# A change to a kernel

A Trainium2 kernel in raw Bass. Each change is traced through the code before it is run; then its result is given, and at the end why.

## The inputs

From the reference program:

~~~python
D_MODEL = 2048
BATCH = 1
SEQ = 256
DEPTH = 1
CHUNK = 64
N_BRANCH = 4
BRANCH_WIDTH = D_MODEL // 2
POOL_WIDTH = BRANCH_WIDTH
POOL_WINDOWS = (2, 4, 8, 16)
POOL_GROUP = POOL_WIDTH // len(POOL_WINDOWS)
SSD_INNER = BRANCH_WIDTH
SSD_HEADDIM = 64
SSD_HEADS = SSD_INNER // SSD_HEADDIM
SSD_STATE = 128
SSD_GROUPS = 4
SSD_HPG = SSD_HEADS // SSD_GROUPS
SSD_CONV = 4
SSD_CONV_DIM = SSD_INNER + 2 * SSD_GROUPS * SSD_STATE
SSD_NORM_GROUPS = SSD_GROUPS
HGRN_KDIM = 128
HGRN_HEADS = BRANCH_WIDTH // HGRN_KDIM
HGRN_VDIM = BRANCH_WIDTH // HGRN_HEADS
HGRN_KEY_WIDTH = HGRN_HEADS * HGRN_KDIM
HGRN_VAL_WIDTH = HGRN_HEADS * HGRN_VDIM
MEM_TOKENS = 256
MEM_HEADS = 4
MEM_WIDTH = BRANCH_WIDTH
MEM_HEAD_DIM = MEM_WIDTH // MEM_HEADS
IN_SPLITS = (POOL_WIDTH, SSD_INNER, SSD_CONV_DIM, SSD_HEADS,
             HGRN_KEY_WIDTH, HGRN_KEY_WIDTH, HGRN_VAL_WIDTH, HGRN_VAL_WIDTH,
             MEM_WIDTH, N_BRANCH * D_MODEL)
IN_COLS = sum(IN_SPLITS)
N_EXPERTS = 64
~~~

## The kernel

This version passes the check below. Parts that the changes do not touch are left out, as marked.

~~~python
import concourse.bass as bass
from concourse import mybir
from concourse.alu_op_type import AluOpType as ALU
f32 = mybir.dt.float32
f32r = mybir.dt.float32r
i32 = mybir.dt.int32
u8 = mybir.dt.uint8
ACT = mybir.ActivationFunctionType
AX = mybir.AxisListType
P = 128
D = 2048
S = 256
TT = S // P
KT = D // P
PARTS = 4
UK, UC = 8, 256
HALVES = 9
QMEM, POOL, FGT, QRY, XS, BC, OGATE, VAL, ZG = range(HALVES)
UP = 2 * HALVES
DBLK = D // UC
UM = 12
N_X = 4
N_KV = 16
N_P0 = N_X + N_KV
N_M0 = N_P0 + PARTS * UP
N_O0 = N_M0 + DBLK * UM
N_S0 = N_O0 + 2 * DBLK
N_D0 = N_S0 + 4
N_UNITS = N_D0 + 2
START = 1
RAW, SPLIT = 3, 2
E = 64
TOPK, GROUPS, TOPG = 8, 8, 4
PAIRS = E // 2
CAP = 64
ROUTED_SCALE = 2.5
MASK_SCORE = -1e4
FE = 256
ALPHA = 2.0 ** 0.25
EPS = 1e-5
LEVELS = 9
NP = 28
def build_trunk(nc, units, params, hnorm, wdt, dtb, alog, poolm, poolw, xtok, lnp, wrt, rbias, wgu, wd, out):
    base = 16512
    def at(name, kb, shape, dt=f32):
        return nc.alloc_sbuf_tensor_at(name, shape, dt, offset=base + int(kb * 1024))
    xhi = at("xhi", 0, [P, KT, S], f32r)
    xlo = at("xlo", 16, [P, KT, S], f32r)
# ... lines 49 to 54 left out
    before = at("before", 89.5, [P, P])
# ... lines 56 to 70 left out
    def tmp(name, shape, dt=f32, start=144):
        n = 1
        for d in shape[1:]:
            n *= d
        t = at(name, start + tok[0], shape, dt)
        tok[0] += (n * 4 + 31) // 32 * 32 / 1024
        assert start + tok[0] <= 207.8, (name, tok[0])
        return t
# ... lines 79 to 113 left out
    N_CONST = 14
# ... lines 115 to 119 left out
    macc = at("macc", 200, [P, 2 * S])
    mtmp = at("mtmp", 202, [P, 2 * S])
    htok = at("h", 144, [P, TT, D])
    lng = [at("ln1_gain", 176, [P, D]), at("ln2_gain", 64, [P, D])]
    lnb = [at("ln1_bias", 184, [P, D]), at("ln2_bias", 72, [P, D])]
    bns = at("bns", 204, [P, TT, 4, 6])
    bna = at("bna", 204.25, [P, TT, 2])
    bnr = at("bnr", 204.5, [P, TT, 4])
    wrt_raw = at("wrt_raw", 192, [P, KT, E])
    wrt_st = at("wrt_stacked", 196, [P, KT, 2 * E], f32r)
    stack_id = at("stack_id", 120, [P, E])
    rsum = at("rsum", 120.5, [P, S])
    sth = at("sth", 112, [P, 2 * S])
    sact = at("sact", 114, [P, 2 * S])
    shi = at("shi", 116, [P, 2, S], f32r)
    slo = at("slo", 118, [P, 2, S], f32r)
    EE = [P, TT, E]
    score, choice, masked, repl, sel, wsel, rtmp = (at(f"router{j}", 121.5 + j * 0.5, EE) for j in range(7))
    gmax = at("gmax", 125, [P, TT, GROUPS, 8])
    gsum = at("gsum", 125.5, [P, TT, GROUPS])
    gcmp = at("gcmp", 125.75, [P, TT, GROUPS, GROUPS])
    gcmp2 = at("gcmp2", 126.25, [P, TT, GROUPS, GROUPS])
    gmask = at("gmask", 126.75, [P, TT, GROUPS])
    gpen = at("gpen", 127, [P, TT, GROUPS])
    top8 = at("top8", 127.25, [P, TT, 8])
    wsum = at("wsum", 127.5, [P, TT, 2])
    rbias_t = at("router_bias", 95.25, [P, E])
    glt = at("group_before", 95, [P, GROUPS, GROUPS])
    acc = at("acc", 128, [P, TT, D])
    EP = E + 4
    rank = at("rank", 205.5, [P, TT, EP])
    wgt = at("wgt", 206.25, [P, TT, EP])
    slots = at("slots", 94.75, [P, CAP])
    rounds = at("rounds", 207.25, [P, 1], i32)
    rcnt = at("rcnt", 207.3125, [P, 4])
    wgu_t = [at("wgu0", 96, [P, 4, 4, 2 * FE]), at("wgu1", 0, [P, 4, 4, 2 * FE])]
    wd_t = [at("wd0", 160, [P, 2, D]), at("wd1", 176, [P, 2, D])]
    xg = at("xg", 32, [P, KT, 2 * CAP])
    ye = at("ye", 40, [P, D])
    pick = at("pick", 56, [P, TT, 2, CAP])
    pickw = at("pickw", 57, [P, TT, 2, CAP])
    pickT = at("pickT", 58, [P, TT, P])
    eth = at("eth", 59, [P, FE])
    eact = at("eact", 60, [P, FE])
    eactT = at("eactT", 61, [P, 2, P])
    bank = [nc.alloc_psum_tensor(f"bank{b}", [P, 512], f32) for b in range(8)]
    def sem(name):
        return nc.alloc_semaphore(name)
    raw_full = [sem(f"raw_full{s}") for s in range(RAW)]
    hi_done, lo_done, unit_used = sem("hi_done"), sem("lo_done"), sem("unit_used")
# ... lines 170 to 172 left out
    NH = 8
    def cnt(i, per, k):
        return i * per + k
    def half_count(p, h):
        return p * UP + (N_KV + 2 * h)
    def dense(pe, n, u, out_bank, act_hi, act_lo, kofs, first, last, tokens_stationary):
        hi, lo = whi[u % SPLIT], wlo[u % SPLIT]
        pe.wait_ge(lo_done, n + 1)
        m = None
        for t in range(2):
            for k in range(UK):
                wh, wl = (w[:, k * UC:(k + 1) * UC] for w in (hi, lo))
                xh, xl = act_hi[:, kofs + k, :], act_lo[:, kofs + k, :]
                for j, (w, x) in enumerate(((wh, xh), (wh, xl), (wl, xh))):
                    if tokens_stationary:
                        lhsT, rhs = x[:, t * P:(t + 1) * P], w
                    else:
                        lhsT, rhs = w[:, t * P:(t + 1) * P], x
                    m = nc.tensor.matmul(out_bank[:, t * UC:(t + 1) * UC], lhsT, rhs,
                                         start=first and t == 0 and k == 0 and j == 0,
                                         stop=last and k == UK - 1 and j == 2, skip_group_check=True)
        m.then_inc(unit_used, 1)
        return m
    def split_hi(act, n, u, dst=None):
        act.wait_ge(raw_full[u % RAW], (n // RAW + 1) * 16 if isinstance(n, int) else n)
        return nc.scalar.activation(whi[u % SPLIT][:, :] if dst is None else dst, raw[u % RAW][:, :], ACT.Copy)
# ... lines 199 to 207 left out
    og = {n: sem("out_" + n) for n in
         "x_in res_ok ln_in stats_ok sd_ok nrm_ok scaled_ok tr_ps hi_ok lo_ok ln_ch w_in whi_ok wlo_ok".split()}
    rt = {n: sem("router_" + n) for n in "ps sum_ok lg_ps exp_ok sel_ok rk_ps ch rounds_ok ready".split()}
    sh = {n: sem("shared_" + n) for n in "th_ok a_ok hi_ok lo_ok acc_ok ch dps".split()}
    ex = {n: sem("expert_" + n) for n in
         "gu_free pick_ok pickw_ok ga_ps xg_act xg_dve gu_ps th_ok a_ok ch at_ps at_ok pt_ps pt_ok y_ps y_ok "
         "sc_ps acc_ok zero round_end out_ok g2".split()}
    gu_full = [sem(f"expert_gu_full{c}") for c in range(4)]
    d_full = [sem(f"expert_d_full{c}") for c in range(2)]
    VC = 35
    def unit_wait(i, per, b, u):
        assert (b + u) % RAW == (b + u) % RAW and per % RAW == 0
        return (i * (per // RAW) + (b + u) // RAW + 1) * 16
# ... lines 221 to 223 left out
    def _(sp):
        for u in range(RAW):
            sp.dma_start(raw[u][:, :], units[u]).then_inc(raw_full[u], 16)
        sp.dma_start(wdt_raw[:, :], wdt).then_inc(dt_in, 16)
        sp.dma_start(par[:, :, :], params).then_inc(par_in, 16)
        sp.dma_start(hnw[:, 0:1], hnorm).then_inc(par_in, 16)
        sp.dma_start(dtbias[:, :], dtb).then_inc(par_in, 16)
        sp.dma_start(aneg[:, :], alog).then_inc(par_in, 16)
        with sp.Fori(1, N_UNITS // RAW) as r:
            for u in range(RAW):
                sp.wait_ge(hi_done, r * RAW + (u + 1 - RAW))
                sp.wait_ge(lo_done, r * RAW + (u + 1 - RAW))
                sp.dma_start(raw[u][:, :], units[r * RAW + u]).then_inc(raw_full[u], 16)
        def load_pair(it, pair):
            for c in range(4):
                for j in range(2):
                    sp.wait_ge(ex["gu_free"], it * 4 + (c + 1))
                    sp.dma_start(wgu_t[j][:, c, :, :], wgu[pair * 2 + j, c]).then_inc(gu_full[c], 16)
            for c in range(2):
                for j in range(2):
                    sp.wait_ge(ex["y_ps"], it * 4 + START)
                    sp.dma_start(wd_t[j][:, c, :], wd[pair * 2 + j, c]).then_inc(d_full[c], 16)
        with sp.Fori(0, PAIRS) as pair:
            load_pair(pair, pair)
        sp.wait_ge(rt["rounds_ok"], 1)
        n_rounds = sp.value_load(rounds[0:1, 0:1], min_val=1, max_val=4)
        with sp.If(n_rounds > 1):
            with sp.Fori(1, n_rounds) as b:
                with sp.Fori(0, PAIRS) as pair:
                    load_pair(b * PAIRS + pair, pair)
        for t in range(TT):
            sp.wait_ge(og["scaled_ok"], TT + t + 1)
            sp.dma_start(out[t * P:(t + 1) * P, :], acc[:, t, :]).then_inc(ex["out_ok"], 16)
        sp.wait_ge(ex["out_ok"], 16 * TT)
    started = [s[n] for n in "cv_ok cx_ps dec_ps dp_ps gs_ok kk_ok o_ps oss_ps p_ok pt_ps sc_ps vh_ok x_ok x_ps y1_ok "
                             "y_ps yh_ok yp_ps ys_ok yss_ps".split()]
    started += [mg[n] for n in "block_ok gate_ok mul_ok".split()] + [og["res_ok"]]
    started += [ex[n] for n in "a_ok acc_ok at_ps ga_ps pt_ok pt_ps xg_act xg_dve y_ok y_ps".split()]
    @block.gpsimd
    def _(pool):
        for one in started:
            pool.sem_inc(one, START)
        chain = [0]
        def link(ins):
            chain[0] += 1
            ins.then_inc(const_ok, 1)
            pool.wait_ge(const_ok, chain[0])
        link(nc.gpsimd.memset(ones[:, :], 1.0))
        link(nc.gpsimd.memset(ident[:, :], 0.0))
        link(nc.gpsimd.memset(quart[:, :, :], 0.25))
        link(nc.gpsimd.affine_select(out=ident[:, :], in_=ident[:, :], compare_op=ALU.not_equal, fill=1.0, base=0,
                                     pattern=[[-1, P]], channel_multiplier=1))
        link(nc.gpsimd.affine_select(out=later[:, :], in_=ones[:, :], compare_op=ALU.is_gt, fill=0.0, base=0,
                                     pattern=[[-1, P]], channel_multiplier=1))
        link(nc.gpsimd.affine_select(out=upto[:, :], in_=ones[:, :], compare_op=ALU.is_ge, fill=0.0, base=0,
                                     pattern=[[1, P]], channel_multiplier=-1))
        link(nc.gpsimd.affine_select(out=before[:, :], in_=ones[:, :], compare_op=ALU.is_gt, fill=0.0, base=0,
                                     pattern=[[1, P]], channel_multiplier=-1))
        for b in (0, 2):
            link(nc.gpsimd.affine_select(out=quart[:, b, :], in_=quart[:, b, :], compare_op=ALU.is_ge, fill=0.0,
                                         base=0, pattern=[[1, P]], channel_multiplier=-1))
        link(nc.gpsimd.iota(xi[:, 0:P], [[1, P]], base=0, channel_multiplier=0))
        link(nc.gpsimd.iota(xi[:, P:2 * P], [[0, P]], base=0, channel_multiplier=1))
        link(nc.gpsimd.iota(slots[:, :], [[1, CAP]], base=0, channel_multiplier=0, allow_small_or_imprecise_dtypes=True))
        link(nc.gpsimd.memset(glt[:, :, :], 1.0))
        link(nc.gpsimd.affine_select(out=glt[:, :, :], in_=glt[:, :, :], compare_op=ALU.is_gt, fill=0.0, base=0,
                                     pattern=[[1, GROUPS], [-1, GROUPS]], channel_multiplier=0))
        assert chain[0] == N_CONST
        with pool.Fori(0, PARTS) as p:
            pool.wait_ge(s["cx_ps"], p + START)
            pool.wait_ge(mem_read, NH)
            pool.wait_ge(unit_used, 2 * NH)
            nc.gpsimd.tensor_copy(vm[:, :, :], vmem[:, :, bass.ts(p, UC)]).then_inc(s["vm_ok"], 1)
        for n in range(4):
            if n == 0:
                pool.wait_ge(s["yp_ok"], 2 * PARTS)
                pool.wait_ge(s["sc_ps"], PARTS + START)
                pool.wait_ge(s["vm_ok"], PARTS)
            if n == 1:
                pool.wait_ge(s["ys_ok"], 2 * PARTS + START)
                pool.wait_ge(s["yh_ok"], PARTS + START)
                pool.wait_ge(s["cx_ok"], PARTS)
                pool.wait_ge(s["yss_ps"], PARTS + START)
            nc.gpsimd.tensor_copy(yhi[n][:, :, :], yT[:, n, :, :]).then_inc(mg["y_hi"], 1)
            pool.wait_ge(mg["y_hi"], n + 1)
            nc.gpsimd.tensor_tensor(ylo[n][:, :, :], yT[:, n, :, :], yhi[n][:, :, :].bitcast(f32), ALU.subtract)\
                .then_inc(mg["y_lo"], 1)
        pool.dma_start(rbias_t[:, :], rbias.partition_broadcast(P)).then_inc(og["w_in"], 16)
        pool.wait_ge(mg["block_ok"], DBLK + START)
        pool.wait_ge(unit_used, N_O0 - N_X)
        for t in range(TT):
            pool.dma_start(htok[:, t, :], xtok[t * P:(t + 1) * P, :]).then_inc(og["x_in"], 16)
        pool.dma_start(wrt_raw[:, :, :], wrt).then_inc(og["w_in"], 16)
        pool.dma_start(lng[0][:, :], lnp[0].partition_broadcast(P)).then_inc(og["ln_in"], 16)
        pool.dma_start(lnb[0][:, :], lnp[1].partition_broadcast(P)).then_inc(og["ln_in"], 16)
        pool.wait_ge(unit_used, N_UNITS - N_X)
        pool.dma_start(lng[1][:, :], lnp[2].partition_broadcast(P)).then_inc(ex["g2"], 16)
        pool.dma_start(lnb[1][:, :], lnp[3].partition_broadcast(P)).then_inc(ex["g2"], 16)
    @block.tensor
    def _(pe):
        pe.wait_ge(lo_done, N_X)
        pe.wait_ge(const_ok, N_CONST)
        pe.wait_ge(dt_w, 2)
# ... lines 327 to 364 left out
            def mm(o, a, b, start=True, stop=True, **kw):
                return nc.tensor.matmul(o, a, b, start=start, stop=stop, **kw)
# ... lines 367 to 512 left out
        def out_half(i, c, u0):
            for j in range(2):
                if j == 1:
                    pe.wait_ge(mg["block_ok"], DBLK + START)
                dense(pe, i + (N_O0 + u0 + j), N_O0 + u0 + j, bank[u0 // 2 % 3], ghi, glo, UK * j, j == 0, j == 1, True)
# ... lines 518 to 528 left out
        for k2 in range(KT // 2):
# ... lines 530 to 534 left out
            for j in range(2):
                for t in range(TT):
                    k = 2 * k2 + j
                    mi = nc.tensor.transpose(b[:, j * S + t * P:j * S + (t + 1) * P], htok[:, t, k * P:(k + 1) * P], ident[:, :])
            mi.then_inc(og["tr_ps"], 1)
        pe.wait_ge(og["lo_ok"], KT // 2)
        pe.wait_ge(og["wlo_ok"], 1)
        for k in range(KT):
            for j, xx in enumerate((xhi, xlo)):
                mi = nc.tensor.matmul(bank[7][:, 0:S], wrt_st[:, k, :], xx[:, k, :], start=k == 0 and j == 0,
                                      stop=k == KT - 1 and j == 1)
        mi.then_inc(rt["ps"], 1)
        for c in range(2):
            for j in range(2):
                n = N_S0 + 2 * c + j
                dense(pe, n, n, bank[c], xhi, xlo, UK * j, j == 0, j == 1, False)
            if c == 0:
                pe.wait_ge(rt["sum_ok"], 1)
                for t in range(TT):
                    mi = nc.tensor.matmul(bank[7][:, S + t * E:S + (t + 1) * E], rsum[:, t * P:(t + 1) * P], stack_id[:, :],
                                          start=True, stop=True)
                mi.then_inc(rt["lg_ps"], 1)
        pe.wait_ge(rt["sel_ok"], 1)
        nc.tensor.matmul(bank[7][:, 0:E], before[:, :], sel[:, 0, :], start=True, stop=True)
# ... lines 559 to 563 left out
        for j in range(2):
            n = N_D0 + j
            pe.wait_ge(lo_done, n + 1)
            for t in range(TT):
                for c in range(2):
# ... lines 569 to 572 left out
                    for f in range(2):
                        sl = slice(f * 1024 + c * 512, f * 1024 + (c + 1) * 512)
                        for jj, (a, w) in enumerate(((shi, whi), (slo, whi), (shi, wlo))):
                            mi = nc.tensor.matmul(b[:, :], a[:, f, t * P:(t + 1) * P], w[n % SPLIT][:, sl],
                                                  start=f == 0 and jj == 0, stop=f == 1 and jj == 2)
                    mi.then_inc(sh["dps"], 1)
        pe.wait_ge(sh["dps"], 8)
        pe.sem_inc(unit_used, 2)
        pe.wait_ge(rt["rounds_ok"], 1)
        pe.sem_inc(ex["gu_free"], 4)
        pe.wait_ge(sh["acc_ok"], 8)
        n_rounds = pe.value_load(rounds[0:1, 0:1], min_val=1, max_val=4)
        with pe.Fori(0, n_rounds) as b:
            def gather(g):
                pe.wait_ge(ex["pick_ok"], b * (PAIRS + 2) + (g + 1))
                for k4 in range(4):
                    pe.wait_ge(ex[("xg_act", "xg_dve")[k4 % 2]], b * (2 * PAIRS + 2) + (g * 2 + k4 // 2) + START)
                    for k in range(4):
                        for t in range(TT):
                            mi = nc.tensor.matmul(bank[k4 % 2][:, k * P:(k + 1) * P],
                                                  htok[:, t, (4 * k4 + k) * P:(4 * k4 + k + 1) * P],
                                                  pick[:, t, :, :].rearrange("p j s -> p (j s)"),
                                                  start=t == 0, stop=t == TT - 1)
                    mi.then_inc(ex["ga_ps"], 1)
            def scatter(i):
                for t in range(TT):
                    for c in range(4):
                        pe.wait_ge(ex["acc_ok"], b * (8 * PAIRS + 8) + i * 8 + max(0, 4 * t + c - 1) + START)
                        nc.tensor.matmul(bank[6 + c % 2][:, :], pickT[:, t, :], ye[:, c * 512:(c + 1) * 512],
                                         start=True, stop=True).then_inc(ex["sc_ps"], 1)
            pe.wait_ge(ex["zero"], b * 2 + 2)
            gather(0)
            with pe.Fori(0, PAIRS) as pair:
                it = b * PAIRS + pair
                pe.wait_ge(ex["xg_act"], b * (2 * PAIRS + 2) + (pair * 2 + 2) + START)
                pe.wait_ge(ex["xg_dve"], b * (2 * PAIRS + 2) + (pair * 2 + 2) + START)
                pe.wait_ge(ex["a_ok"], it + START)
                for c in range(4):
# ... lines 611 to 616 left out
                gather(pair + 1)
                pe.wait_ge(ex["a_ok"], it + 1 + START)
                pe.wait_ge(ex["pt_ok"], it + START)
                for f in range(2):
                    mi = nc.tensor.transpose(bank[2][:, f * P:(f + 1) * P], eact[:, f * P:(f + 1) * P], ident[:, :])
                mi.then_inc(ex["at_ps"], 1)
                pe.wait_ge(ex["y_ok"], it * 4 + START)
                scatter(pair)
                pe.wait_ge(ex["pickw_ok"], it + 1)
                pe.wait_ge(ex["at_ok"], it + 1)
                for t in range(TT):
                    mi = nc.tensor.transpose(bank[2][:, S + t * P:S + (t + 1) * P],
                                             pickw[:, t, :, :].rearrange("p j s -> p (j s)"), ident[:, :])
                mi.then_inc(ex["pt_ps"], 1)
                for c in range(4):
                    pe.wait_ge(ex["y_ok"], it * 4 + max(0, c - 1) + START)
                    for f in range(2):
                        pe.wait_ge(d_full[f], it * 32 + 32)
                        for j in range(2):
                            mi = nc.tensor.matmul(bank[4 + c % 2][CAP * j:CAP * j + CAP, :], eactT[:, f, CAP * j:CAP * j + CAP],
                                                  wd_t[j][:, f, c * 512:(c + 1) * 512], start=f == 0, stop=f == 1)
                    mi.then_inc(ex["y_ps"], 1)
            pe.wait_ge(ex["y_ok"], b * (4 * PAIRS) + 4 * PAIRS + START)
            pe.wait_ge(ex["pt_ok"], b * PAIRS + PAIRS + START)
            scatter(PAIRS)
    @block.scalar
    def _(act):
# ... lines 644 to 650 left out
        def hi(n, u, count):
            act.wait_ge(raw_full[u % RAW], count)
            act.wait_ge(unit_used, n - N_X - SPLIT + 1)
            nc.scalar.activation(whi[u % SPLIT][:, :], raw[u % RAW][:, :], ACT.Copy).then_inc(hi_done, 1)
        def hi_first(n):
            act.wait_ge(raw_full[n % RAW], (n // RAW + 1) * 16)
            nc.scalar.activation(whi[n % SPLIT][:, :], raw[n % RAW][:, :], ACT.Copy).then_inc(hi_done, 1)
# ... lines 658 to 681 left out
            def b3(b):
                return bank[b][:, :].rearrange("p (t c) -> p t c", t=2)
# ... lines 684 to 779 left out
                    g = (3, 5, 8, 11).index(u)
                    nc.scalar.activation(sig[:, g, :], bank[2 * g][:, :], ACT.Tanh, scale=0.5)\
                        .then_inc(mg["gate_ok"], 1)
        with act.Fori(0, 2) as r:
            for u in range(4, 10):
                hi(r * 6 + (N_O0 + u), N_O0 + u, unit_wait(r, 6, N_O0, u))
        def norm_part(k):
            for t in range(TT):
                act.wait_ge(og["stats_ok"], k * TT + t + 1)
                nc.scalar.activation(bnr[:, t, 1:2], bnr[:, t, 0:1], ACT.Sqrt).then_inc(og["sd_ok"], 1)
            for t in range(TT):
                v = (htok, acc)[k][:, t, :]
                act.wait_ge(og["ln_ch"], k * TT + t + 1)
                nc.scalar.activation(v, v, ACT.Identity, scale=bnr[:, t, 2:3], bias=bnr[:, t, 3:4]).then_inc(og["nrm_ok"], 1)
        act.wait_ge(og["w_in"], 32)
        nc.scalar.activation(wrt_st[:, :, 0:E], wrt_raw[:, :, :], ACT.Copy).then_inc(og["whi_ok"], 1)
        norm_part(0)
        for k2 in range(KT // 2):
            act.wait_ge(og["tr_ps"], k2 + 1)
            nc.scalar.activation(xhi[:, 2 * k2:2 * k2 + 2, :], bank[3 + k2 % 4][:, :].rearrange("p (k t) -> p k t", k=2),
                                 ACT.Copy).then_inc(og["hi_ok"], 1)
        for n in (N_S0, N_S0 + 1):
            hi(n, n, (n // RAW + 1) * 16)
        act.wait_ge(rt["ps"], 1)
        nc.scalar.activation(rsum[:, :], bank[7][:, 0:S], ACT.Copy).then_inc(rt["sum_ok"], 1)
        for n in (N_S0 + 2, N_S0 + 3):
            hi(n, n, (n // RAW + 1) * 16)
# ... lines 807 to 813 left out
        act.wait_ge(sh["a_ok"], 1)
        nc.scalar.activation(shi[:, :, :], sact[:, :].rearrange("p (c t) -> p c t", c=2), ACT.Copy).then_inc(sh["hi_ok"], 1)
        act.wait_ge(rt["rounds_ok"], 1)
        n_rounds = act.value_load(rounds[0:1, 0:1], min_val=1, max_val=4)
        with act.Fori(0, n_rounds) as b:
            def gathered(g, gu):
                act.wait_ge(ex["gu_free"], gu * 4 + 4)
                for k4 in (0, 2):
                    act.wait_ge(ex["ga_ps"], b * (4 * PAIRS + 4) + (g * 4 + k4 + 1) + START)
                    nc.scalar.activation(xg[:, 4 * k4:4 * k4 + 4, :], bank[0][:, :].rearrange("p (k s) -> p k s", k=4),
                                         ACT.Copy).then_inc(ex["xg_act"], 1)
            gathered(0, b * PAIRS)
            with act.Fori(0, PAIRS) as pair:
                it = b * PAIRS + pair
                act.wait_ge(ex["gu_free"], it * 4 + 8)
                nc.scalar.activation(eth[:, :], bank[3][:, 0:FE], ACT.Tanh, scale=0.5).then_inc(ex["th_ok"], 1)
                gathered(pair + 1, it + 1)
                act.wait_ge(ex["at_ps"], it + 1 + START)
                act.wait_ge(ex["y_ps"], it * 4 + START)
                nc.scalar.activation(eactT[:, :, :], bank[2][:, 0:S].rearrange("p (f s) -> p f s", f=2), ACT.Copy)\
                    .then_inc(ex["at_ok"], 1)
                act.wait_ge(ex["pt_ps"], it + 1 + START)
                act.wait_ge(ex["sc_ps"], b * (8 * PAIRS + 8) + (pair * 8 + 8))
                nc.scalar.activation(pickT[:, :, :], bank[2][:, S:2 * S].rearrange("p (t s) -> p t s", t=TT), ACT.Copy)\
                    .then_inc(ex["pt_ok"], 1)
                for c in range(4):
                    act.wait_ge(ex["y_ps"], it * 4 + (c + 1) + START)
                    nc.scalar.activation(ye[:, c * 512:(c + 1) * 512], bank[4 + c % 2][:, :], ACT.Copy)\
                        .then_inc(ex["y_ok"], 1)
        norm_part(1)
    @block.vector
    def _(dve):
        V = nc.vector
        def lo(u, n, dst=None, src_hi=None):
            dve.wait_ge(hi_done, n + 1)
            V.tensor_tensor(wlo[u % SPLIT][:, :], raw[u % RAW][:, :], whi[u % SPLIT][:, :].bitcast(f32),
                            ALU.subtract).then_inc(lo_done, 1)
# ... lines 851 to 862 left out
        def link(ins):
            chain[0] += 1
            ins.then_inc(dt_chain, 1)
            dve.wait_ge(dt_chain, chain[0])
# ... lines 867 to 920 left out
            def step(ins):
                c[0] += 1
                ins.then_inc(s["vch"], 1)
                dve.wait_ge(s["vch"], cnt(p, VC, c[0]))
            def b3(b):
                return bank[b][:, :].rearrange("p (t c) -> p t c", t=2)
            def par_of(j):
                return prm[:, j:j + 1]
            def conv(i):
                step(V.tensor_scalar(cv[:, i, :], up[:, i, 3:3 + S], par_of(4 * i + 3), par_of(16 + i), ALU.mult, ALU.add))
                for j in range(2, -1, -1):
                    ins = V.scalar_tensor_tensor(cv[:, i, :], up[:, i, j:j + S], par_of(4 * i + j), cv[:, i, :],
                                                 ALU.mult, ALU.add)
                    if j > 0 or i % 2 == 0:
                        step(ins)
                    else:
                        ins.then_inc(s["cv_ok"], 1)
                        dve.wait_ge(s["cv_ok"], cnt(p, 2, 1 + i // 2) + START)
            def lev_step(ins, k):
                ins.then_inc(s["lev_ok"], 1)
                dve.wait_ge(s["lev_ok"], cnt(p, 17, k))
# ... lines 942 to 966 left out
            def flat(t):
                return t[:, :, :].rearrange("p a b -> p (a b)")
# ... lines 969 to 1077 left out
            def mstep(ins):
                c[0] += 1
                ins.then_inc(mg["ch"], 1)
                dve.wait_ge(mg["ch"], b * 5 + c[0])
# ... lines 1082 to 1104 left out
        def residual(cnt_used, cols, k):
            dve.wait_ge(unit_used, cnt_used)
            hs = htok[:, :, cols]
            V.scalar_tensor_tensor(hs, hs, ALPHA, bank[k % 3][:, :].rearrange("p (t c) -> p t c", t=TT), ALU.mult,
                                   ALU.add).then_inc(og["res_ok"], 1)
# ... lines 1110 to 1120 left out
        def lstep(ins):
            lch[0] += 1
            ins.then_inc(rt["ch"], 1)
            dve.wait_ge(rt["ch"], lch[0])
# ... lines 1125 to 1138 left out
        def norm_scale(k):
            src = (htok, acc)[k]
            for t in range(TT):
                dve.wait_ge(og["nrm_ok"], k * TT + t + 1)
                lstep(V.tensor_tensor(src[:, t, :], src[:, t, :], lng[k][:, :], ALU.mult))
                V.tensor_tensor(src[:, t, :], src[:, t, :], lnb[k][:, :], ALU.add).then_inc(og["scaled_ok"], 1)
# ... lines 1145 to 1151 left out
        for k2 in range(KT // 2):
            dve.wait_ge(og["hi_ok"], k2 + 1)
            sl = slice(2 * k2, 2 * k2 + 2)
            V.tensor_tensor(xlo[:, sl, :], bank[3 + k2 % 4][:, :].rearrange("p (k t) -> p k t", k=2),
                            xhi[:, sl, :].bitcast(f32), ALU.subtract).then_inc(og["lo_ok"], 1)
        for n in (N_S0, N_S0 + 1):
            lo(n, n)
        dve.wait_ge(og["scaled_ok"], TT)
        lstep(V.tensor_scalar(acc[:, :, :], htok[:, :, :], ALPHA, None, ALU.mult))
        for n in (N_S0 + 2, N_S0 + 3):
            lo(n, n)
        dve.wait_ge(og["w_in"], 32)
        dve.wait_ge(rt["exp_ok"], 1)
        lstep(V.tensor_scalar(score[:, :, :], score[:, :, :], 1.0, None, ALU.add))
        lstep(V.reciprocal(score[:, :, :], score[:, :, :]))
# ... lines 1167 to 1195 left out
        V.scalar_tensor_tensor(sact[:, :], sact[:, :], 0.5, bank[1][:, :], ALU.mult, ALU.mult).then_inc(sh["a_ok"], 1)
# ... lines 1197 to 1213 left out
        lstep(V.tensor_scalar(rcnt[:, 2:3], rcnt[:, 0:1], float(2 * CAP), rcnt[:, 1:2], ALU.is_gt, ALU.add))
        lstep(V.tensor_scalar(rcnt[:, 3:4], rcnt[:, 0:1], float(3 * CAP), rcnt[:, 2:3], ALU.is_gt, ALU.add))
        V.tensor_scalar(rounds[:, 0:1], rcnt[:, 3:4], 1.0, None, ALU.add).then_inc(rt["rounds_ok"], 1)
        for i in range(8):
            j, t, cc = i // 4, i // 2 % 2, i % 2
            dve.wait_ge(sh["dps"], i + 1)
            a = acc[:, t, j * 1024 + cc * 512:j * 1024 + (cc + 1) * 512]
            V.tensor_tensor(a, a, bank[2 + i % 5][:, :], ALU.add).then_inc(sh["acc_ok"], 1)
        dve.wait_ge(sh["acc_ok"], 8)
        dve.wait_ge(rt["rounds_ok"], 1)
        dve.wait_ge(unit_used, N_UNITS - N_X)
        n_rounds = dve.value_load(rounds[0:1, 0:1], min_val=1, max_val=4)
        with dve.Fori(0, n_rounds) as b:
            PK = PAIRS + 2
            def choose(g):
                r = rank[:, :, bass.ds(g * 2, 2)].unsqueeze(3).broadcast_to([P, TT, 2, CAP])
                sl = slots[:, :].unsqueeze(1).unsqueeze(1).broadcast_to([P, TT, 2, CAP])
                V.tensor_tensor(pick[:, :, :, :], sl, r, ALU.is_equal).then_inc(ex["pick_ok"], 1)
            def gathered(g, used):
                dve.wait_ge(ex["gu_free"], used * 4 + 4)
                for k4 in (1, 3):
                    dve.wait_ge(ex["ga_ps"], b * (4 * PAIRS + 4) + (g * 4 + k4 + 1) + START)
                    V.tensor_copy(xg[:, 4 * k4:4 * k4 + 4, :], bank[1][:, :].rearrange("p (k s) -> p k s", k=4))\
                        .then_inc(ex["xg_dve"], 1)
            def add_out(i):
                for t in range(TT):
                    for c in range(4):
                        dve.wait_ge(ex["sc_ps"], b * (8 * PAIRS + 8) + (i * 8 + 4 * t + c + 1))
                        a = acc[:, t, c * 512:(c + 1) * 512]
                        V.tensor_tensor(a, a, bank[6 + c % 2][:, :], ALU.add).then_inc(ex["acc_ok"], 1)
            V.memset(ye[:, :], 0.0).then_inc(ex["zero"], 1)
            V.memset(pickT[:, :, :], 0.0).then_inc(ex["zero"], 1)
            dve.wait_ge(ex["ga_ps"], b * (4 * PAIRS + 4) + START)
            choose(0)
            gathered(0, b * PAIRS)
            choose(1)
            with dve.Fori(0, PAIRS) as pair:
# ... lines 1251 to 1253 left out
                V.scalar_tensor_tensor(eact[:, :], eth[:, :], 1.0, bank[3][:, 0:FE], ALU.add, ALU.mult).then_inc(ex["ch"], 1)
# ... lines 1255 to 1262 left out
                V.tensor_tensor(pickw[:, :, :, :], pickw[:, :, :, :],
                                wgt[:, :, bass.ds(pair * 2, 2)].unsqueeze(3).broadcast_to([P, TT, 2, CAP]), ALU.mult)\
                    .then_inc(ex["pickw_ok"], 1)
                gathered(pair + 1, it + 1)
                choose(pair + 2)
                dve.wait_ge(ex["acc_ok"], b * (8 * PAIRS + 8) + pair * 8 + START)
                add_out(pair)
            dve.wait_ge(ex["acc_ok"], b * (8 * PAIRS + 8) + 8 * PAIRS + START)
            add_out(PAIRS)
            dve.wait_ge(ex["pick_ok"], b * PK + PK)
            dve.wait_ge(ex["pickw_ok"], b * PAIRS + PAIRS)
            dve.wait_ge(ex["sc_ps"], b * (8 * PAIRS + 8) + (8 * PAIRS + 8))
            V.tensor_scalar(rank[:, :, :], rank[:, :, :], float(CAP), None, ALU.subtract).then_inc(ex["round_end"], 1)
            dve.wait_ge(ex["round_end"], b * (PAIRS + 1) + (PAIRS + 1))
            dve.wait_ge(ex["acc_ok"], b * (8 * PAIRS + 8) + (8 * PAIRS + 8) + START)
# ... lines 1278 to 1281 left out
def _unit(w):
    return w.reshape(UK, P, UC).transpose(1, 0, 2).reshape(P, UK * UC)
def _columns(w):
    return [_unit(w[k:k + UK * P]) for k in range(0, w.shape[0], UK * P)]
def kernel(**inputs):
# ... lines 1287 to 1291 left out
    W = PARTS * UC
# ... lines 1293 to 1332 left out
    def tiles(w):
        return w.reshape(-1, P, w.shape[-1]).transpose(1, 0, 2)
    gate_up = np.concatenate([v["w_exp_gate"][0], v["w_exp_up"][0]], axis=2)
    arrays = {
# ... lines 1337 to 1340 left out
        "dtb": np.broadcast_to(np.tile(v["dt_bias"][0], TT), (P, TT * 16)),
        "alog": np.broadcast_to(np.tile(v["a_log"][0], TT), (P, TT * 16)),
# ... lines 1343 to 1353 left out
    handles = [nc.dram_tensor(k, a.shape, mybir.dt.from_np(a.dtype), kind="ExternalInput").ap() for k, a in arrays.items()]
    out = nc.dram_tensor("out", (S, D), f32, kind="ExternalOutput").ap()
# ... lines 1356 to 1359 left out
~~~

## The check

Each version is built for the chip and then run in the instruction-level simulator with its race detector on. The run must end, and the outputs must be finite and agree with the reference within bounds. A version can fail by a data race, a semaphore race, a deadlock, NaN or inf, wrong values, a read of memory that it has not written, or a refusal by the build. The simulator fills memory that was never written with NaN and refuses most reads of bytes that still belong to an earlier tile. The race detector takes semaphore waits and drains, with what follows from them, as order. Queue order serves between TensorE's matmuls and transposes, except in the row-tile case below; on another engine it does not order a compute instruction's write after an earlier compute instruction's read, whatever the distance. It also counts as data races, when nothing orders them, two engines on one PSUM bank and 32-partition quadrant, reads included; two matmuls from different row tiles of one tiling mode into one bank and quadrant; and two Pool instructions in which different Q7 cores both read or both write the same 16 partitions, the cores being counted from each operand's start partition. A wait on an engine's compute instruction covers its earlier compute instructions. Most reads of SBUF or PSUM bytes last written under another tensor's name are refused, padding included.

## Change 1, to the kernel above

~~~diff
--- before.py
+++ after.py
@@ -120,29 +120,31 @@
     macc = at("macc", 200, [P, 2 * S])
     mtmp = at("mtmp", 202, [P, 2 * S])
     htok = at("h", 144, [P, TT, D])
-    lng = [at("ln1_gain", 176, [P, D]), at("ln2_gain", 64, [P, D])]
-    lnb = [at("ln1_bias", 184, [P, D]), at("ln2_bias", 72, [P, D])]
+    lng = [at("ln1_gain", 96, [P, D]), at("ln2_gain", 64, [P, D])]
+    lnb = [at("ln1_bias", 104, [P, D]), at("ln2_bias", 72, [P, D])]
     bns = at("bns", 204, [P, TT, 4, 6])
     bna = at("bna", 204.25, [P, TT, 2])
     bnr = at("bnr", 204.5, [P, TT, 4])
     wrt_raw = at("wrt_raw", 192, [P, KT, E])
     wrt_st = at("wrt_stacked", 196, [P, KT, 2 * E], f32r)
-    stack_id = at("stack_id", 120, [P, E])
-    rsum = at("rsum", 120.5, [P, S])
-    sth = at("sth", 112, [P, 2 * S])
-    sact = at("sact", 114, [P, 2 * S])
-    shi = at("shi", 116, [P, 2, S], f32r)
-    slo = at("slo", 118, [P, 2, S], f32r)
+    hhi = at("hhi", 112, [P, KT, S], f32r)
+    hlo = at("hlo", 128, [P, KT, S], f32r)
+    stack_id = at("stack_id", 95.5, [P, E])
+    rsum = at("rsum", 104.5, [P, S])
+    sth = at("sth", 96, [P, 2 * S])
+    sact = at("sact", 98, [P, 2 * S])
+    shi = at("shi", 100, [P, 2, S], f32r)
+    slo = at("slo", 102, [P, 2, S], f32r)
     EE = [P, TT, E]
-    score, choice, masked, repl, sel, wsel, rtmp = (at(f"router{j}", 121.5 + j * 0.5, EE) for j in range(7))
-    gmax = at("gmax", 125, [P, TT, GROUPS, 8])
-    gsum = at("gsum", 125.5, [P, TT, GROUPS])
-    gcmp = at("gcmp", 125.75, [P, TT, GROUPS, GROUPS])
-    gcmp2 = at("gcmp2", 126.25, [P, TT, GROUPS, GROUPS])
-    gmask = at("gmask", 126.75, [P, TT, GROUPS])
-    gpen = at("gpen", 127, [P, TT, GROUPS])
-    top8 = at("top8", 127.25, [P, TT, 8])
-    wsum = at("wsum", 127.5, [P, TT, 2])
+    score, choice, masked, repl, sel, wsel, rtmp = (at(f"router{j}", 105.5 + j * 0.5, EE) for j in range(7))
+    gmax = at("gmax", 109, [P, TT, GROUPS, 8])
+    gsum = at("gsum", 109.5, [P, TT, GROUPS])
+    gcmp = at("gcmp", 109.75, [P, TT, GROUPS, GROUPS])
+    gcmp2 = at("gcmp2", 110.25, [P, TT, GROUPS, GROUPS])
+    gmask = at("gmask", 110.75, [P, TT, GROUPS])
+    gpen = at("gpen", 111, [P, TT, GROUPS])
+    top8 = at("top8", 111.25, [P, TT, 8])
+    wsum = at("wsum", 111.5, [P, TT, 2])
     rbias_t = at("router_bias", 95.25, [P, E])
     glt = at("group_before", 95, [P, GROUPS, GROUPS])
     acc = at("acc", 128, [P, TT, D])
@@ -152,13 +154,16 @@
     slots = at("slots", 94.75, [P, CAP])
     rounds = at("rounds", 207.25, [P, 1], i32)
     rcnt = at("rcnt", 207.3125, [P, 4])
-    wgu_t = [at("wgu0", 96, [P, 4, 4, 2 * FE]), at("wgu1", 0, [P, 4, 4, 2 * FE])]
-    wd_t = [at("wd0", 160, [P, 2, D]), at("wd1", 176, [P, 2, D])]
+    wgu_t = [at("wgu0", 0, [P, 4, 4, 2 * FE]), at("wgu1", 160, [P, 4, 4, 2 * FE])]
+    wd_t = [at("wd0", 112, [P, 2, D]), at("wd1", 96, [P, 2, D])]
     xg = at("xg", 32, [P, KT, 2 * CAP])
-    ye = at("ye", 40, [P, D])
+    yehi = at("ye_hi", 40, [P, D], f32r)
+    yelo = at("ye_lo", 48, [P, D], f32r)
     pick = at("pick", 56, [P, TT, 2, CAP])
     pickw = at("pickw", 57, [P, TT, 2, CAP])
-    pickT = at("pickT", 58, [P, TT, P])
+    pickT = at("pickT", 58, [P, TT, P], f32r)
+    pickwT = at("pickwT", 62, [P, TT * P])
+    wslot = at("wslot", 63, [P, 1])
     eth = at("eth", 59, [P, FE])
     eact = at("eact", 60, [P, FE])
     eactT = at("eactT", 61, [P, 2, P])
@@ -210,7 +215,7 @@
     rt = {n: sem("router_" + n) for n in "ps sum_ok lg_ps exp_ok sel_ok rk_ps ch rounds_ok ready".split()}
     sh = {n: sem("shared_" + n) for n in "th_ok a_ok hi_ok lo_ok acc_ok ch dps".split()}
     ex = {n: sem("expert_" + n) for n in
-         "gu_free pick_ok pickw_ok ga_ps xg_act xg_dve gu_ps th_ok a_ok ch at_ps at_ok pt_ps pt_ok y_ps y_ok "
+         "gu_free wslot_ok y_split pick_ok pickw_ok ga_ps xg_act xg_dve gu_ps th_ok a_ok ch at_ps at_ok pt_ps pt_ok y_ps y_ok "
          "sc_ps acc_ok zero round_end out_ok g2".split()}
     gu_full = [sem(f"expert_gu_full{c}") for c in range(4)]
     d_full = [sem(f"expert_d_full{c}") for c in range(2)]
@@ -234,18 +239,22 @@
                 sp.wait_ge(hi_done, r * RAW + (u + 1 - RAW))
                 sp.wait_ge(lo_done, r * RAW + (u + 1 - RAW))
                 sp.dma_start(raw[u][:, :], units[r * RAW + u]).then_inc(raw_full[u], 16)
+        def load_down(pair):
+            for c in range(2):
+                for j in range(2):
+                    sp.dma_start(wd_t[j][:, c, :], wd[pair * 2 + j, c]).then_inc(d_full[c], 16)
         def load_pair(it, pair):
             for c in range(4):
                 for j in range(2):
-                    sp.wait_ge(ex["gu_free"], it * 4 + (c + 1))
+                    sp.wait_ge(ex["gu_free"], it * 4 + (c - 3) + START)
                     sp.dma_start(wgu_t[j][:, c, :, :], wgu[pair * 2 + j, c]).then_inc(gu_full[c], 16)
-            for c in range(2):
-                for j in range(2):
-                    sp.wait_ge(ex["y_ps"], it * 4 + START)
-                    sp.dma_start(wd_t[j][:, c, :], wd[pair * 2 + j, c]).then_inc(d_full[c], 16)
-        with sp.Fori(0, PAIRS) as pair:
+            sp.wait_ge(ex["y_ps"], it * 4 + START)
+            load_down(pair)
+        sp.wait_ge(sh["dps"], 8)
+        sp.wait_ge(rt["rounds_ok"], 1)
+        load_down(0)
+        with sp.Fori(1, PAIRS) as pair:
             load_pair(pair, pair)
-        sp.wait_ge(rt["rounds_ok"], 1)
         n_rounds = sp.value_load(rounds[0:1, 0:1], min_val=1, max_val=4)
         with sp.If(n_rounds > 1):
             with sp.Fori(1, n_rounds) as b:
@@ -258,7 +267,7 @@
     started = [s[n] for n in "cv_ok cx_ps dec_ps dp_ps gs_ok kk_ok o_ps oss_ps p_ok pt_ps sc_ps vh_ok x_ok x_ps y1_ok "
                              "y_ps yh_ok yp_ps ys_ok yss_ps".split()]
     started += [mg[n] for n in "block_ok gate_ok mul_ok".split()] + [og["res_ok"]]
-    started += [ex[n] for n in "a_ok acc_ok at_ps ga_ps pt_ok pt_ps xg_act xg_dve y_ok y_ps".split()]
+    started += [ex[n] for n in "a_ok acc_ok at_ps ga_ps gu_free pt_ok pt_ps xg_act xg_dve y_ok y_ps y_split".split()]
     @block.gpsimd
     def _(pool):
         for one in started:
@@ -316,6 +325,9 @@
         pool.dma_start(wrt_raw[:, :, :], wrt).then_inc(og["w_in"], 16)
         pool.dma_start(lng[0][:, :], lnp[0].partition_broadcast(P)).then_inc(og["ln_in"], 16)
         pool.dma_start(lnb[0][:, :], lnp[1].partition_broadcast(P)).then_inc(og["ln_in"], 16)
+        for c in range(4):
+            for j in range(2):
+                pool.dma_start(wgu_t[j][:, c, :, :], wgu[j, c]).then_inc(gu_full[c], 16)
         pool.wait_ge(unit_used, N_UNITS - N_X)
         pool.dma_start(lng[1][:, :], lnp[2].partition_broadcast(P)).then_inc(ex["g2"], 16)
         pool.dma_start(lnb[1][:, :], lnp[3].partition_broadcast(P)).then_inc(ex["g2"], 16)
@@ -540,14 +552,14 @@
         pe.wait_ge(og["lo_ok"], KT // 2)
         pe.wait_ge(og["wlo_ok"], 1)
         for k in range(KT):
-            for j, xx in enumerate((xhi, xlo)):
+            for j, xx in enumerate((hhi, hlo)):
                 mi = nc.tensor.matmul(bank[7][:, 0:S], wrt_st[:, k, :], xx[:, k, :], start=k == 0 and j == 0,
                                       stop=k == KT - 1 and j == 1)
         mi.then_inc(rt["ps"], 1)
         for c in range(2):
             for j in range(2):
                 n = N_S0 + 2 * c + j
-                dense(pe, n, n, bank[c], xhi, xlo, UK * j, j == 0, j == 1, False)
+                dense(pe, n, n, bank[c], hhi, hlo, UK * j, j == 0, j == 1, False)
             if c == 0:
                 pe.wait_ge(rt["sum_ok"], 1)
                 for t in range(TT):
@@ -579,7 +591,6 @@
         pe.wait_ge(sh["dps"], 8)
         pe.sem_inc(unit_used, 2)
         pe.wait_ge(rt["rounds_ok"], 1)
-        pe.sem_inc(ex["gu_free"], 4)
         pe.wait_ge(sh["acc_ok"], 8)
         n_rounds = pe.value_load(rounds[0:1, 0:1], min_val=1, max_val=4)
         with pe.Fori(0, n_rounds) as b:
@@ -598,9 +609,11 @@
                 for t in range(TT):
                     for c in range(4):
                         pe.wait_ge(ex["acc_ok"], b * (8 * PAIRS + 8) + i * 8 + max(0, 4 * t + c - 1) + START)
-                        nc.tensor.matmul(bank[6 + c % 2][:, :], pickT[:, t, :], ye[:, c * 512:(c + 1) * 512],
-                                         start=True, stop=True).then_inc(ex["sc_ps"], 1)
-            pe.wait_ge(ex["zero"], b * 2 + 2)
+                        for j, y in enumerate((yehi, yelo)):
+                            mi = nc.tensor.matmul(bank[6 + c % 2][:, :], pickT[:, t, :], y[:, c * 512:(c + 1) * 512],
+                                                  start=j == 0, stop=j == 1)
+                        mi.then_inc(ex["sc_ps"], 1)
+            pe.wait_ge(ex["zero"], b * 3 + 3)
             gather(0)
             with pe.Fori(0, PAIRS) as pair:
                 it = b * PAIRS + pair
@@ -620,7 +633,7 @@
                 for f in range(2):
                     mi = nc.tensor.transpose(bank[2][:, f * P:(f + 1) * P], eact[:, f * P:(f + 1) * P], ident[:, :])
                 mi.then_inc(ex["at_ps"], 1)
-                pe.wait_ge(ex["y_ok"], it * 4 + START)
+                pe.wait_ge(ex["y_split"], it * 4 + START)
                 scatter(pair)
                 pe.wait_ge(ex["pickw_ok"], it + 1)
                 pe.wait_ge(ex["at_ok"], it + 1)
@@ -629,14 +642,14 @@
                                              pickw[:, t, :, :].rearrange("p j s -> p (j s)"), ident[:, :])
                 mi.then_inc(ex["pt_ps"], 1)
                 for c in range(4):
-                    pe.wait_ge(ex["y_ok"], it * 4 + max(0, c - 1) + START)
+                    pe.wait_ge(ex["y_split"], it * 4 + max(0, c - 1) + START)
                     for f in range(2):
                         pe.wait_ge(d_full[f], it * 32 + 32)
                         for j in range(2):
                             mi = nc.tensor.matmul(bank[4 + c % 2][CAP * j:CAP * j + CAP, :], eactT[:, f, CAP * j:CAP * j + CAP],
                                                   wd_t[j][:, f, c * 512:(c + 1) * 512], start=f == 0, stop=f == 1)
                     mi.then_inc(ex["y_ps"], 1)
-            pe.wait_ge(ex["y_ok"], b * (4 * PAIRS) + 4 * PAIRS + START)
+            pe.wait_ge(ex["y_split"], b * (4 * PAIRS) + 4 * PAIRS + START)
             pe.wait_ge(ex["pt_ok"], b * PAIRS + PAIRS + START)
             scatter(PAIRS)
     @block.scalar
@@ -796,7 +809,7 @@
         norm_part(0)
         for k2 in range(KT // 2):
             act.wait_ge(og["tr_ps"], k2 + 1)
-            nc.scalar.activation(xhi[:, 2 * k2:2 * k2 + 2, :], bank[3 + k2 % 4][:, :].rearrange("p (k t) -> p k t", k=2),
+            nc.scalar.activation(hhi[:, 2 * k2:2 * k2 + 2, :], bank[3 + k2 % 4][:, :].rearrange("p (k t) -> p k t", k=2),
                                  ACT.Copy).then_inc(og["hi_ok"], 1)
         for n in (N_S0, N_S0 + 1):
             hi(n, n, (n // RAW + 1) * 16)
@@ -817,7 +830,7 @@
         n_rounds = act.value_load(rounds[0:1, 0:1], min_val=1, max_val=4)
         with act.Fori(0, n_rounds) as b:
             def gathered(g, gu):
-                act.wait_ge(ex["gu_free"], gu * 4 + 4)
+                act.wait_ge(ex["gu_free"], gu * 4 + START)
                 for k4 in (0, 2):
                     act.wait_ge(ex["ga_ps"], b * (4 * PAIRS + 4) + (g * 4 + k4 + 1) + START)
                     nc.scalar.activation(xg[:, 4 * k4:4 * k4 + 4, :], bank[0][:, :].rearrange("p (k s) -> p k s", k=4),
@@ -825,7 +838,7 @@
             gathered(0, b * PAIRS)
             with act.Fori(0, PAIRS) as pair:
                 it = b * PAIRS + pair
-                act.wait_ge(ex["gu_free"], it * 4 + 8)
+                act.wait_ge(ex["gu_free"], it * 4 + 4 + START)
                 nc.scalar.activation(eth[:, :], bank[3][:, 0:FE], ACT.Tanh, scale=0.5).then_inc(ex["th_ok"], 1)
                 gathered(pair + 1, it + 1)
                 act.wait_ge(ex["at_ps"], it + 1 + START)
@@ -833,13 +846,15 @@
                 nc.scalar.activation(eactT[:, :, :], bank[2][:, 0:S].rearrange("p (f s) -> p f s", f=2), ACT.Copy)\
                     .then_inc(ex["at_ok"], 1)
                 act.wait_ge(ex["pt_ps"], it + 1 + START)
+                act.wait_ge(ex["y_split"], it * 4 + START)
+                nc.scalar.activation(pickwT[:, :], bank[2][:, S:2 * S], ACT.Copy, accum_out=wslot[:, :])\
+                    .then_inc(ex["wslot_ok"], 1)
+                act.wait_ge(ex["wslot_ok"], it + 1)
                 act.wait_ge(ex["sc_ps"], b * (8 * PAIRS + 8) + (pair * 8 + 8))
-                nc.scalar.activation(pickT[:, :, :], bank[2][:, S:2 * S].rearrange("p (t s) -> p t s", t=TT), ACT.Copy)\
-                    .then_inc(ex["pt_ok"], 1)
                 for c in range(4):
                     act.wait_ge(ex["y_ps"], it * 4 + (c + 1) + START)
-                    nc.scalar.activation(ye[:, c * 512:(c + 1) * 512], bank[4 + c % 2][:, :], ACT.Copy)\
-                        .then_inc(ex["y_ok"], 1)
+                    nc.scalar.activation(yehi[:, c * 512:(c + 1) * 512], bank[4 + c % 2][:, :], ACT.Copy,
+                                         scale=wslot[:, :]).then_inc(ex["y_ok"], 1)
         norm_part(1)
     @block.vector
     def _(dve):
@@ -1152,12 +1167,10 @@
         for k2 in range(KT // 2):
             dve.wait_ge(og["hi_ok"], k2 + 1)
             sl = slice(2 * k2, 2 * k2 + 2)
-            V.tensor_tensor(xlo[:, sl, :], bank[3 + k2 % 4][:, :].rearrange("p (k t) -> p k t", k=2),
-                            xhi[:, sl, :].bitcast(f32), ALU.subtract).then_inc(og["lo_ok"], 1)
+            V.tensor_tensor(hlo[:, sl, :], bank[3 + k2 % 4][:, :].rearrange("p (k t) -> p k t", k=2),
+                            hhi[:, sl, :].bitcast(f32), ALU.subtract).then_inc(og["lo_ok"], 1)
         for n in (N_S0, N_S0 + 1):
             lo(n, n)
-        dve.wait_ge(og["scaled_ok"], TT)
-        lstep(V.tensor_scalar(acc[:, :, :], htok[:, :, :], ALPHA, None, ALU.mult))
         for n in (N_S0 + 2, N_S0 + 3):
             lo(n, n)
         dve.wait_ge(og["w_in"], 32)
@@ -1214,11 +1227,14 @@
         lstep(V.tensor_scalar(rcnt[:, 2:3], rcnt[:, 0:1], float(2 * CAP), rcnt[:, 1:2], ALU.is_gt, ALU.add))
         lstep(V.tensor_scalar(rcnt[:, 3:4], rcnt[:, 0:1], float(3 * CAP), rcnt[:, 2:3], ALU.is_gt, ALU.add))
         V.tensor_scalar(rounds[:, 0:1], rcnt[:, 3:4], 1.0, None, ALU.add).then_inc(rt["rounds_ok"], 1)
+        dve.wait_ge(rt["ps"], 1)
+        dve.wait_ge(unit_used, N_D0 - N_X)
         for i in range(8):
             j, t, cc = i // 4, i // 2 % 2, i % 2
             dve.wait_ge(sh["dps"], i + 1)
-            a = acc[:, t, j * 1024 + cc * 512:j * 1024 + (cc + 1) * 512]
-            V.tensor_tensor(a, a, bank[2 + i % 5][:, :], ALU.add).then_inc(sh["acc_ok"], 1)
+            sl = slice(j * 1024 + cc * 512, j * 1024 + (cc + 1) * 512)
+            V.scalar_tensor_tensor(acc[:, t, sl], htok[:, t, sl], ALPHA, bank[2 + i % 5][:, :], ALU.mult, ALU.add)\
+                .then_inc(sh["acc_ok"], 1)
         dve.wait_ge(sh["acc_ok"], 8)
         dve.wait_ge(rt["rounds_ok"], 1)
         dve.wait_ge(unit_used, N_UNITS - N_X)
@@ -1230,7 +1246,7 @@
                 sl = slots[:, :].unsqueeze(1).unsqueeze(1).broadcast_to([P, TT, 2, CAP])
                 V.tensor_tensor(pick[:, :, :, :], sl, r, ALU.is_equal).then_inc(ex["pick_ok"], 1)
             def gathered(g, used):
-                dve.wait_ge(ex["gu_free"], used * 4 + 4)
+                dve.wait_ge(ex["gu_free"], used * 4 + START)
                 for k4 in (1, 3):
                     dve.wait_ge(ex["ga_ps"], b * (4 * PAIRS + 4) + (g * 4 + k4 + 1) + START)
                     V.tensor_copy(xg[:, 4 * k4:4 * k4 + 4, :], bank[1][:, :].rearrange("p (k s) -> p k s", k=4))\
@@ -1241,7 +1257,8 @@
                         dve.wait_ge(ex["sc_ps"], b * (8 * PAIRS + 8) + (i * 8 + 4 * t + c + 1))
                         a = acc[:, t, c * 512:(c + 1) * 512]
                         V.tensor_tensor(a, a, bank[6 + c % 2][:, :], ALU.add).then_inc(ex["acc_ok"], 1)
-            V.memset(ye[:, :], 0.0).then_inc(ex["zero"], 1)
+            V.memset(yehi[:, :], 0.0).then_inc(ex["zero"], 1)
+            V.memset(yelo[:, :], 0.0).then_inc(ex["zero"], 1)
             V.memset(pickT[:, :, :], 0.0).then_inc(ex["zero"], 1)
             dve.wait_ge(ex["ga_ps"], b * (4 * PAIRS + 4) + START)
             choose(0)
@@ -1267,6 +1284,14 @@
                 choose(pair + 2)
                 dve.wait_ge(ex["acc_ok"], b * (8 * PAIRS + 8) + pair * 8 + START)
                 add_out(pair)
+                dve.wait_ge(ex["wslot_ok"], it + 1)
+                V.tensor_scalar(pickT[:, :, :], bank[2][:, S:2 * S].rearrange("p (t s) -> p t s", t=TT), 0.0, None,
+                                ALU.is_gt).then_inc(ex["pt_ok"], 1)
+                for c in range(4):
+                    dve.wait_ge(ex["y_ok"], it * 4 + (c + 1) + START)
+                    sl = slice(c * 512, (c + 1) * 512)
+                    V.scalar_tensor_tensor(yelo[:, sl], bank[4 + c % 2][:, :], wslot[:, :], yehi[:, sl].bitcast(f32),
+                                           ALU.mult, ALU.subtract).then_inc(ex["y_split"], 1)
             dve.wait_ge(ex["acc_ok"], b * (8 * PAIRS + 8) + 8 * PAIRS + START)
             add_out(PAIRS)
             dve.wait_ge(ex["pick_ok"], b * PK + PK)
~~~

### Trace

1. Hunks, in order.
 - Addresses: `lng[0]` and `lnb[0]` move to 96–112. New `hhi` 112–128 and `hlo` 128–144. Router and shared scratch go to 95.5–111.6.
 - Expert buffers: `wgu0` 0–32, `wgu1` 160–192, `wd0` 112–128, `wd1` 96–112, `yehi` 40–48, `yelo` 48–56, `pickT` f32r, `pickwT` 62–63, `wslot` 63.
 - Semaphores `wslot_ok` and `y_split` are added; `gu_free` and `y_split` join `started`.
 - SP: `load_down(0)` and pairs from 1. Pool: pair 0 of `wgu`.
 - PE: `hhi`/`hlo` operands, the `gu_free` increment of 4 removed, two matmuls per scatter chunk, `y_split` waits, `zero` at 3 per round.
 - ACT: `hhi`, `pickwT` with `accum_out`, scaled `yehi`.
 - DVE: `hlo`, the early `acc` write removed, `acc` formed from `htok`, three memsets, then `pickT` and `yelo`.

2. Sizes. `hhi` is 16·256·4 = 16 KiB, ending at 128; `hlo` ends at 144, where `htok` begins. A `wgu_t` is 4·4·512·4 = 32 KiB: 0–32, and 160–192 ending where `wrt_raw` begins. `wd_t` is 16 KiB: 96–112 and 112–128. `yelo` ends at 56 where `pick` begins; `eactT` ends at 62; `pickwT` is 1 KiB; `wslot` at 63 precedes `lng[1]` at 64. In the scratch, `slo` ends at 104, `rsum` covers 104.5–105.5, the seven router tiles 105.5–109, and `wsum` stays under 112. `stack_id` covers 95.5–95.75, after `router_bias`. No two live neighbours collide.

3. Does the early Pool load of `wgu0` and `wgu1` overwrite live bytes? It follows `pool.wait_ge(mg["block_ok"], DBLK + START)` and `pool.wait_ge(unit_used, N_O0 - N_X)`. With N_X=4, N_P0=20, N_M0=92, N_O0=188, all units before the output phase are consumed. The printed later readers of `xhi`/`xlo` now take `hhi`/`hlo`, so 0–32 is free. `lng[0]` has left 176–192. The tenants of 160–176, and of 96–112 where `lng[0]` now lands, are declared in left-out lines; nothing printed places `ghi` or `glo` there. No fault can be shown.

4. Is `lng[0]` destroyed before its read? Its reader is `norm_scale(0)`. `rsum` is written after `rt["ps"]`, which follows `pe.wait_ge(og["lo_ok"], KT // 2)`; the `hlo` subtracts come after `norm_scale(0)` on DVE. The removed `dve.wait_ge(og["scaled_ok"], TT)` matters because DVE later writes router tiles over bytes it read itself. DVE also waits `hi_ok`, from ACT after `tr_ps`, from PE transposes of the normalised `htok`. PE's wait for `scaled_ok` is in left-out lines 518–534. Those transposes need it already, and the chain then orders the reads.

5. `hhi` and `hlo` readers. ACT writes `hhi` after `tr_ps`, and those transposes follow the output matmuls on PE. `hlo` lies under `acc`. DVE's first write to `acc` waits `rt["ps"]` for the router matmuls and `unit_used >= N_D0 - N_X` = 204. Unit n counts at n−N_X+1, so 204 means unit 207 is consumed. That closes `hlo`. `htok` is final by the same chain, so the new `scalar_tensor_tensor` reads settled data, with one PSUM input.

6. Down weights. `load_down(0)` overwrites `hhi`, `shi`, `slo` and the router tiles. It follows `sp.wait_ge(sh["dps"], 8)` and `rt["rounds_ok"]`. TensorE matmuls complete in program order, so dps 8 covers the reads of `hhi`, `shi` and `slo`, and `shi` being ready covers ACT's reads of `sact`. `rounds_ok` covers DVE's router work, the printed lines after it touching only `acc`, `htok` and expert tiles. For pair 1, `y_ps >= 5` means pair 0's four chunks are done.

7. `gu_free` counts. It starts at START=1. SP's load for pair 1, chunk c waits 4+c−3+1 = c+2; after pair 0's chunk c the value is 1+c+1 = c+2. For it=31, c=3 the wait is 125, which is 1+31·4. `gathered` waits gu·4+1 and the tanh waits it·4+5, each 3 below the old values, matching the removed 4 and the added 1. Could Pool's and SP's increments of `gu_full` mix? SP's second load needs `gu_free`, which PE raises after consuming the first; the first threshold is 32, all Pool's. The exact wait is in left-out 611–616.

8. Scatter inputs. Memsets give `zero` 3, then 6 in round two, matching `b * 3 + 3`. At pair 0 `scatter(0)` reads zeros. Later `scatter(pair)` waits `y_split >= it*4+1`, covering all four `yelo` chunks and, through `y_ok`, `yehi`. `pt_ok >= it+1` covers `pickT`. Each `sc_ps` increment sits on the `yelo` matmul, last of its group.

9. Overwrites in a pair. ACT writes `yehi` after `sc_ps >= ... pair*8+8`. DVE writes `pickT` and `yelo` after `add_out(pair)`, which waits for the same eight. `wslot` is rewritten after `y_split >= it*4+START`, so DVE's previous reads are over, as are ACT's through `y_ok`. ACT's own read of `wslot` follows `act.wait_ge(ex["wslot_ok"], it + 1)`. Round-two memsets follow `sc_ps` for `scatter(PAIRS)`, itself behind the last `y_split`.

10. PSUM. In bank 2, ACT's `pickwT` read completes before DVE's read through `wslot_ok`, and PE's next transpose waits `pt_ok`. In banks 4 and 5, DVE follows ACT through `y_ok`. PE's chunk 2 into bank 4 waits `y_split >= it*4+1+START`, which is chunk 0 finished; chunk 3 waits for chunk 1. No unordered pair appears.

11. Cycle search. PE order is gate/up, `gather(pair+1)`, eact transposes, `scatter(pair)`, pickw transposes, down. DVE reaches `add_out` before `wslot_ok`; ACT needs `pt_ps`, which PE gives after the scatter. The down chunks then pass PE, ACT, DVE, PE. Nothing waits on its own successor. The last pair ends with `scatter(PAIRS)`, needing `pt_ok` and `y_split`, both issued by then.

12. Values. `pickwT` rows are slots. If a slot holds at most one token, the row sum is that token's weight, and `is_gt 0.0` recovers the 0/1 pick for a positive weight. `yehi` plus `yelo` then carries the weighted output through an exact 0/1 matrix. Empty slots get 0. `accum_out` sums along the free dimension, as the Trainium skill's activation page says.

13. Operand rules. A `[P,1]` pointer scale on ACT is stated as allowed, as is a pointer scalar with one PSUM input on DVE. Memsets into f32r tiles are new; the Trainium skill does not say whether a build refuses that dtype, so no finding rests there.

14. Weighing. No printed line yields a certain or possible fault. The riskiest new access is `hlo` under `acc`, closed by `dve.wait_ge(unit_used, N_D0 - N_X)` with `rt["ps"]`. What remains open is the f32r memset and the unseen tenants of 96–112 and 160–176. The forecast is a pass.

Verdict before the run: it passes the check (chance of passing: 70 in 100).

### Result

The version was refused by the build.

~~~text
AssertionError: memset: ap has dtype dt.float32r, which MEMSET cannot write (the compiler back end fails NEFF generation with NCC_IXCG864, an ISA check); memset a float32 bitcast of the access pattern instead, ap.bitcast(dt.float32), which fills it with the constant's float32 bits (a float32r matmul truncates the low 12 mantissa bits of whatever the tile holds)
  line 1381, in kernel: build_trunk(nc, *handles, out)
  line 859, in build_trunk: @block.vector
  line 1260, in _: V.memset(yehi[:, :], 0.0).then_inc(ex["zero"], 1)
~~~

## Trying a fix

The message says that `V.memset(yehi[:, :], 0.0)` has an access pattern of dtype float32r, which MEMSET cannot write. Change 1 declares `yehi`, `yelo` and `pickT` with `f32r`; before it, `ye` and `pickT` were float32 and their memsets were legal. The build stops at the first of three such memsets on DVE, so `yelo` and `pickT` would be refused next. Step 13 raised this dtype as an open question but drew no finding from it. A repair can zero the same bytes through a float32 view and leave the tiles float32r for the scatter matmuls. The view belongs at the three memsets: declaring the tiles float32 would change the matmul operands. Zero has the same bits in both dtypes, so no rounding arises.

~~~diff
--- before.py
+++ after.py
@@ -1258,7 +1258,7 @@
                         a = acc[:, t, c * 512:(c + 1) * 512]
                         V.tensor_tensor(a, a, bank[6 + c % 2][:, :], ALU.add).then_inc(ex["acc_ok"], 1)
-            V.memset(yehi[:, :], 0.0).then_inc(ex["zero"], 1)
-            V.memset(yelo[:, :], 0.0).then_inc(ex["zero"], 1)
-            V.memset(pickT[:, :, :], 0.0).then_inc(ex["zero"], 1)
+            V.memset(yehi[:, :].bitcast(f32), 0.0).then_inc(ex["zero"], 1)
+            V.memset(yelo[:, :].bitcast(f32), 0.0).then_inc(ex["zero"], 1)
+            V.memset(pickT[:, :, :].bitcast(f32), 0.0).then_inc(ex["zero"], 1)
             dve.wait_ge(ex["ga_ps"], b * (4 * PAIRS + 4) + START)
             choose(0)
~~~

All three memsets now write float32, and the kernel already takes such views with `yhi[n][:, :, :].bitcast(f32)`. The same tensors, bytes and `zero` increments remain, so `b * 3 + 3` still holds and no space is added. The risk lies in what the refusal hid: the early load of `wgu0` and `wgu1` over tenants declared in left-out lines, `accum_out` into `wslot`, and the new scatter handshakes. The printed waits close those, so a pass is likelier than not. Chance of passing: 77 in 100.

The patched version stopped with an error in the simulator.

~~~text
RuntimeError: Attempt to update semaphore #234 expert_gu_full0 but it's being used by a software dma
~~~

### A second try, on top of the first

The dtype refusal is gone and the run reaches the simulator, so the first cause was right; a fault it hid now shows. The message says that `expert_gu_full0` was updated while in use by a software DMA. Change 1 issues pair 0 through `pool.dma_start(wgu_t[j][:, c, :, :], wgu[j, c])`, a descriptor path in software, while `load_pair` on SP raises the same `gu_full[c]` from hardware queues. Before the change SP alone raised all four. Each of the four is shared in this way, so a repair needs one kind of issuer. PE's waits on `gu_full` lie in left-out lines, likely `it * 32 + 32`, so a second semaphore cannot reach them. SP should issue pair 0 after its unit loop, under Pool's two waits.

~~~diff
--- before.py
+++ after.py
@@ -251,4 +251,9 @@
             sp.wait_ge(ex["y_ps"], it * 4 + START)
             load_down(pair)
+        sp.wait_ge(mg["block_ok"], DBLK + START)
+        sp.wait_ge(unit_used, N_O0 - N_X)
+        for c in range(4):
+            for j in range(2):
+                sp.dma_start(wgu_t[j][:, c, :, :], wgu[j, c]).then_inc(gu_full[c], 16)
         sp.wait_ge(sh["dps"], 8)
         sp.wait_ge(rt["rounds_ok"], 1)
@@ -326,7 +331,4 @@
         pool.dma_start(lng[0][:, :], lnp[0].partition_broadcast(P)).then_inc(og["ln_in"], 16)
         pool.dma_start(lnb[0][:, :], lnp[1].partition_broadcast(P)).then_inc(og["ln_in"], 16)
-        for c in range(4):
-            for j in range(2):
-                pool.dma_start(wgu_t[j][:, c, :, :], wgu[j, c]).then_inc(gu_full[c], 16)
         pool.wait_ge(unit_used, N_UNITS - N_X)
         pool.dma_start(lng[1][:, :], lnp[2].partition_broadcast(P)).then_inc(ex["g2"], 16)
~~~

Only SP now raises `gu_full`, and each semaphore still receives 32 for pair 0, so every later threshold holds. The load still precedes the shared down product's completion. Both of Pool's waits are repeated, and SP has by then seen `hi_done` at 207, so the order is at least as strong; no wait there depends on the load. The remaining risk is the tenants of 160 to 192 in left-out lines and the expert handshakes. Chance of passing: 80 in 100.

The patched version passed the check.

The run confirms both cures for the check; the patched version was not run on a chip. The SP placement gives up part of the early start: the load now stands behind the unit loop. So "The load still precedes the shared down product's completion" is not assured. Nor do "The printed waits close those" cover left-out tenants. "so a second semaphore cannot reach them" guesses at left-out lines and overlooks a forward by `pool.sem_inc`, untested.

## Why change 1 failed

Two rules decide the case. The first comes from the build's message: a memset needs an access pattern of a dtype that MEMSET can write. Before the change `ye` and `pickT` took the default `dt=f32` of `at`, which kept their memsets legal. The float32 view changes the dtype of the write alone; the tiles and the matmul operands stay float32r.

The second comes from the simulator: a semaphore in use by a software DMA may not be updated from another side. As the Trainium skill's DMA page has it, a DMA issued from GpSimd gets its descriptors in software and one issued from SP gets them in hardware. Before the change the printed raises of `gu_full` all stood in `load_pair` on SP, so each semaphore had one kind of issuer. With pair 0 on SP as well, that holds again, and each semaphore still gets two increments of 16 for the pair. The order between the two loads was never the matter.

On a chip. The build refuses this version, so no program exists and nothing reaches a chip.

The trace in hindsight. Step 13 met the first fault and let it go: "Memsets into f32r tiles are new", with no finding. Step 14 then listed it as open and forecast a pass. Its sentence "No printed line yields a certain or possible fault" is false: the three memset lines, with the printed f32r declarations, are one fault, and the Pool load of pair 0 is another.

The printed code gave a hint of the first without proving the rule. No memset printed in the passing version names a tile that a printed line declares as f32r. The printed lines there fill float32r tiles by `activation`, `tensor_copy` or `tensor_tensor`, and elementwise instructions read them back through `.bitcast(f32)`. The new memsets had no precedent in the printed lines.

Step 8 counted the three memsets for the semaphore: 3, then 6, against `b * 3 + 3`. That count is right but says nothing of legality.

Step 7 came close to the second fault with "Could Pool's and SP's increments of `gu_full` mix?" It answered by order and by the threshold of 32. It did not ask whether Pool's software DMAs and SP's hardware DMAs may raise one semaphore at all. The printed lines pointed that way too: no printed line of the passing version raises one DMA semaphore from both queues.

To carry over. When a change retypes a tile from float32 to float32r, check the dtype at every instruction that writes it; a memset needs an access pattern of a dtype that MEMSET can write, such as a float32 bitcast. When a change moves a DMA to another engine, check that its semaphore is not raised both by Pool's software DMAs and by another engine's hardware DMAs, even where the counts and the order are right.
